# A change to a kernel

A Trainium2 kernel in Tile. Each change is traced through the code before it is run; then its result is given, and at the end why.

## The inputs

From the reference program:

~~~python
D_MODEL = 2048
BATCH = 1
SEQ = 256
DEPTH = 1
HEAD_DIM = 128
MOBA_HEADS = D_MODEL // (2 * HEAD_DIM)
MOBA_BLOCK = 256
MOBA_TOPK = 3
MOBA_Q_CHUNK = 64
DIFF_HEADS = D_MODEL // (4 * HEAD_DIM)
DIFF_V_DIM = 2 * HEAD_DIM
DIFF_Q_BLOCK = 128
ROT_DIM = HEAD_DIM // 4
ROPE_THETA = 500000.0
D_FF = 4 * D_MODEL
PLE_DIM = 256
NORM_EPS = 1e-6
MOBA_WIDTH = MOBA_HEADS * HEAD_DIM
DIFF_QK_WIDTH = DIFF_HEADS * 2 * HEAD_DIM
DIFF_V_WIDTH = DIFF_HEADS * DIFF_V_DIM
IN_WIDTH = 3 * MOBA_WIDTH + 2 * DIFF_QK_WIDTH + DIFF_V_WIDTH + 2 * D_MODEL
kernel_name = "hybrid_moba_diffattn_gated_block"
F32 = jnp.float32
_drawn_inputs = setup_inputs
def setup_inputs(seed: int = 0) -> dict:
    key = jax.random.key(seed)
    ks = jax.random.split(key, 24)
    n = lambda k_, shape, s: jax.random.normal(k_, shape, F32) * s
    gain = lambda k_, dim: 1.0 + 0.02 * jax.random.normal(k_, (DEPTH, dim), F32)
    return {
        "x": n(ks[0], (BATCH, SEQ, D_MODEL), 1.0),
        "p": n(ks[1], (DEPTH, BATCH, SEQ, PLE_DIM), 1.0),
        "w_in": n(ks[2], (DEPTH, D_MODEL, IN_WIDTH), D_MODEL ** -0.5),
        "w_br_moba": n(ks[3], (DEPTH, MOBA_WIDTH, D_MODEL), MOBA_WIDTH ** -0.5),
        "w_br_diff": n(ks[4], (DEPTH, DIFF_V_WIDTH, D_MODEL), DIFF_V_WIDTH ** -0.5),
        "w_out": n(ks[5], (DEPTH, D_MODEL, D_MODEL), D_MODEL ** -0.5),
        "lambda_q1": n(ks[6], (DEPTH, HEAD_DIM), 0.1),
        "lambda_k1": n(ks[7], (DEPTH, HEAD_DIM), 0.1),
        "lambda_q2": n(ks[8], (DEPTH, HEAD_DIM), 0.1),
        "lambda_k2": n(ks[9], (DEPTH, HEAD_DIM), 0.1),
        "diff_subln_g": gain(ks[10], DIFF_V_DIM),
        "g_mix_pre": gain(ks[11], D_MODEL),
        "g_mix_post": gain(ks[12], D_MODEL),
        "w_up": n(ks[13], (DEPTH, D_MODEL, D_FF), D_MODEL ** -0.5),
        "w_down": n(ks[14], (DEPTH, D_FF, D_MODEL), D_FF ** -0.5),
        "g_mlp_pre": gain(ks[15], D_MODEL),
        "g_mlp_post": gain(ks[16], D_MODEL),
        "w_ple_proj": n(ks[17], (DEPTH, PLE_DIM, D_MODEL), PLE_DIM ** -0.5),
        "w_ple_gate": n(ks[18], (DEPTH, D_MODEL, D_MODEL), D_MODEL ** -0.5),
        "g_ple_pre": gain(ks[19], D_MODEL),
        "g_ple_post": gain(ks[20], D_MODEL),
    }
def setup_inputs(seed=0):
    import zlib
    import numpy as np
    out = dict(_drawn_inputs(seed))
    spreads = {}
    factors = {'diff_subln_g': 4.232,
     'g_mix_post': 4.345,
     'g_mlp_pre': 13.602,
     'g_mlp_post': 19.779,
     'g_ple_pre': 34.001,
     'g_ple_post': 26.587}
    for name, (base, spread) in spreads.items():
        noise = np.random.default_rng([zlib.crc32(name.encode()), seed]).standard_normal(out[name].shape)
        drawn = base * np.exp(spread * noise) if base else spread * noise
        out[name] = __import__('jax').numpy.asarray(drawn.astype(out[name].dtype))
    for name, factor in factors.items():
        out[name] = (out[name] * factor).astype(out[name].dtype)
    return out
~~~

## The kernel

This version passes the check below.

~~~python
import math
from collections import deque
from contextlib import ExitStack
import numpy as np
import concourse.bass as bass
import concourse.tile as tile
from concourse import mybir
from concourse._compat import with_exitstack
F32 = mybir.dt.float32
F32R = mybir.dt.float32r
I32 = mybir.dt.int32
AF = mybir.ActivationFunctionType
ALU = mybir.AluOpType
AX = mybir.AxisListType
PSUM = bass.MemoryType.PSUM
P = 128
T = 256
D = 2048
NT = D // P
DFF = 8192
PLE = 256
HD = 128
ROT = 32
HALF = 16
THETA = 500000.0
EPS = 1e-6
CW = 512
KT = 2
LAMBDA_INIT = 0.8 - 0.6 * math.exp(-0.3 * 0)
SCALE = HD ** -0.5
NEG = -3.0e38
NB = 7
NRAW = 4
AHEAD = 5
WAIT = (4, 6)
POOLN = (2, 1, 2, 1, 2, 1, 2, 1)
C_ID = 0
C_MASK = 128
C_COS = 384
C_SIN = 448
C_END = 512
def shape_constants():
    c = np.zeros((P, C_END), np.float32)
    c[:, C_ID:C_ID + P] = np.eye(P, dtype=np.float32)
    i = np.arange(P)
    c[:, C_MASK + P:C_MASK + 2 * P] = np.where(i[None, :] <= i[:, None], np.float32(0), np.float32(NEG))
    inv = np.float32(1.0) / np.power(np.float32(THETA), np.arange(HALF, dtype=np.float32) * np.float32(2.0) / np.float32(ROT))
    ang = np.arange(T, dtype=np.float32)[:, None] * inv.astype(np.float32)[None, :]
    cos, sin = np.cos(ang).astype(np.float32), np.sin(ang).astype(np.float32)
    for m in range(2):
        r = slice(m * P, (m + 1) * P)
        c[:, C_COS + m * ROT:C_COS + (m + 1) * ROT] = np.concatenate([cos[r], cos[r]], 1)
        c[:, C_SIN + m * ROT:C_SIN + (m + 1) * ROT] = np.concatenate([-sin[r], sin[r]], 1)
    return c
class Chunk:
    def __init__(self, w, kts, col, src, lead=0, trail=0):
        self.w, self.kts, self.col, self.src = w, kts, col, src
        self.post = self.hook = self.ahead = None
        self.pool = {}
        self.fine = len(kts) == 2
        n = len(kts) // KT
        self.subs = [kts[i * KT:(i + 1) * KT] for i in range(n)]
        both = [(s, m) for s in range(lead, n - trail) for m in range(2)]
        self.order = [(s, 0) for s in range(lead)] + [(s, 1) for s in range(lead)] + both
        self.order += [(s, m) for m in range(2) for s in range(n - trail, n)]
@with_exitstack
def tile_hybrid_block(ctx: ExitStack, tc: tile.TileContext, a, out: bass.AP):
    nc = tc.nc
    pe, act, dve = nc.tensor, nc.scalar, nc.vector
    x_d = a["x"][0]
    p_d = a["p"][0, 0]
    w_in, w_bm, w_bd, w_out = a["w_in"][0], a["w_br_moba"][0], a["w_br_diff"][0], a["w_out"][0]
    w_up, w_down, w_pp, w_pg = a["w_up"][0], a["w_down"][0], a["w_ple_proj"][0], a["w_ple_gate"][0]
    cst = ctx.enter_context(tc.tile_pool(name="cst", bufs=1))
    wp = ctx.enter_context(tc.tile_pool(name="wp", bufs=1))
    tp = ctx.enter_context(tc.tile_pool(name="tp", bufs=1))
    sm = ctx.enter_context(tc.tile_pool(name="sm", bufs=4))
    ps = ctx.enter_context(tc.tile_pool(name="ps", bufs=1, space=PSUM))
    ctx.enter_context(tc.manual_schedule())
    def aux(name):
        return ps.tile([P, 512], F32, name=name, tag="aux", bufs=4)
    con = cst.tile([P, C_END], F32, name="con")
    ident = con[:, C_ID:C_ID + P]
    mask = con[:, C_MASK:C_MASK + 2 * P]
    gT = [cst.tile([P, NT], F32, name=f"gT{i}") for i in range(3)]
    gr = [cst.tile([NT, P], F32, name=f"gr{i}") for i in range(3)]
    lamv = cst.tile([P, 4, HD], F32, name="lamv")
    gsub = cst.tile([P, 2 * HD], F32, name="gsub")
    lam = cst.tile([P, 1], F32, name="lam")
    nc.sync.dma_start(con[:, 0:P], a["consts"][:, 0:P])
    nc.sync.dma_start(gr[0], a["g_mix_pre"][0].rearrange("(k p) -> k p", p=P))
    def load_small():
        for i, g in ((1, "g_mlp_pre"), (2, "g_ple_pre")):
            nc.sync.dma_start(gr[i], a[g][0].rearrange("(k p) -> k p", p=P))
        nc.sync.dma_start(con[:, P:C_END], a["consts"][:, P:C_END])
        for i, n in enumerate(("lambda_q1", "lambda_k1", "lambda_q2", "lambda_k2")):
            nc.sync.dma_start(lamv[:, i, :], a[n][0:1, :].to_broadcast([P, HD]))
        nc.sync.dma_start(gsub, a["diff_subln_g"][0:1, :].to_broadcast([P, 2 * HD]))
    def setup_gain(i):
        g_ps = aux("g_ps")
        pe.transpose(g_ps[:, 0:NT], gr[i], ident[0:NT, 0:NT])
        dve.tensor_copy(gT[i], g_ps[:, 0:NT])
    def setup_lambda():
        lp = sm.tile([P, 2, HD], F32, name="lp", bufs=1)
        lv = lamv.rearrange("p (a b) d -> p a b d", b=2)
        dve.tensor_mul(lp, lv[:, :, 0, :], lv[:, :, 1, :])
        ls = sm.tile([P, 2], F32, name="ls", bufs=1)
        dve.tensor_reduce(ls, lp, AX.X, ALU.add)
        le = sm.tile([P, 2], F32, name="le", bufs=1)
        act.activation(le, ls, AF.Exp)
        nl = sm.tile([P, 1], F32, name="nl", bufs=1)
        dve.tensor_sub(nl, le[:, 1:2], le[:, 0:1])
        dve.tensor_scalar(lam, nl, -LAMBDA_INIT, None, op0=ALU.add)
        dve.tensor_scalar(gsub, gsub, 1.0 - LAMBDA_INIT, None, op0=ALU.mult)
    def rstd(ss, n, out_ap, tag):
        w = ss.shape[-1]
        v = sm.tile([P, w], F32, name="v", tag=f"v{tag}", bufs=2)
        dve.tensor_scalar(v, ss, 1.0 / n, EPS, op0=ALU.mult, op1=ALU.add)
        yi = sm.tile([P, w], I32, name="yi", tag=f"yi{tag}", bufs=2)
        dve.tensor_scalar(yi, v.bitcast(I32), 1, None, op0=ALU.logical_shift_right)
        y = sm.tile([P, w], F32, name="y", tag=f"y{tag}", bufs=2)
        dve.tensor_scalar(y.bitcast(I32), yi, -1.0, 1597463007.0, op0=ALU.mult, op1=ALU.add)
        dve.tensor_scalar(v, v, -0.5, None, op0=ALU.mult)
        t = sm.tile([P, w], F32, name="t", tag=f"t{tag}", bufs=2)
        for i in range(3):
            if w == 1:
                dve.tensor_scalar(t, v, y, y, op0=ALU.mult, op1=ALU.mult)
            else:
                dve.tensor_mul(t, y, y)
                dve.tensor_mul(t, t, v)
            dve.scalar_tensor_tensor(out_ap if i == 2 else y, t, 1.5, y, op0=ALU.add, op1=ALU.mult)
    class Tbuf:
        def __init__(self, tag, name):
            self.t = [tp.tile([P, 4, 2, T], F32R, name=f"{name}{i}", tag=tag, bufs=4) for i in range(4)]
            self.hi = [t[:, :, 0, :] for t in self.t]
            self.lo = [t[:, :, 1, :] for t in self.t]
        def get(self, kt, m):
            g, j = divmod(kt, 4)
            s = slice(m * P, (m + 1) * P)
            return self.hi[g][:, j, s], self.lo[g][:, j, s]
        def both(self, kt):
            return self.t[kt // 4][:, kt % 4].rearrange("p a t -> p (a t)")
    def split(hi, lo, src):
        act.activation(hi, src, AF.Copy)
        dve.tensor_sub(lo, src, hi.bitcast(F32))
    def turn(src):
        t_ps = aux("t_ps")
        for j in range(4):
            pe.transpose(t_ps[:, j * P:(j + 1) * P], src[:, j * P:(j + 1) * P], ident)
        return t_ps.rearrange("p (j t) -> p j t", j=4)
    def turned(t_ps, dst, kg, m, gain=None):
        s = slice(m * P, (m + 1) * P)
        if gain is not None:
            ug = sm.tile([P, 4, P], F32, name="ug", tag="w2", bufs=4)
            dve.tensor_mul(ug, t_ps, gT[gain][:, 4 * kg:4 * kg + 4].unsqueeze(2).to_broadcast([P, 4, P]))
            t_ps = ug
        split(dst.hi[kg][:, :, s], dst.lo[kg][:, :, s], t_ps)
    chunks = []
    todo = []
    conv = {}
    state = {"conv": 0, "used": 0}
    tasks = deque()
    def convert(i):
        c, s = todo[i]
        kts = c.subs[s]
        n = len(kts)
        raw = wp.tile([P, KT, CW], F32, name="raw", tag="raw", bufs=NRAW)
        k0 = kts[0] * P
        nc.sync.dma_start(raw[:, :n, :], c.w[k0:k0 + n * P, c.col:c.col + CW].rearrange("(k p) c -> p k c", p=P))
        hi = wp.tile([P, KT, CW], F32R, name="whi", tag="whi", bufs=NB)
        lo = wp.tile([P, KT, CW], F32R, name="wlo", tag="wlo", bufs=NB)
        np_ = c.pool.get(s, 0)
        cuts = [slice(j, j + 1) for j in range(n)] if i < 2 else [slice(0, n)]
        for j in cuts:
            act.activation(hi[:, j], raw[:, j], AF.Copy)
        for j in cuts if np_ in (0, n) else [slice(0, np_), slice(np_, n)]:
            eng = nc.gpsimd if j.start < np_ else dve
            eng.tensor_sub(lo[:, j], raw[:, j], hi[:, j].bitcast(F32))
        conv[i] = (hi, lo)
    def ensure(i):
        last = min(i, state["used"] + NB - 1, len(todo) - 1)
        while state["conv"] <= last:
            convert(state["conv"])
            state["conv"] += 1
    def tick():
        for t in list(tasks):
            if next(t, "end") == "end":
                tasks.remove(t)
    def finish(t):
        if t in tasks:
            for _ in t:
                pass
            tasks.remove(t)
    def start(t):
        tasks.append(t)
        return t
    def plan(cs):
        for c in cs:
            c.base = len(todo)
            todo.extend((c, s) for s in range(len(c.subs)))
    def run(c):
        n = len(c.subs)
        acc = [ps.tile([P, CW], F32, name=f"acc{m}", tag="acc", bufs=4) for m in range(2)]
        left = {s: 2 for s in range(n)}
        done = [0, 0]
        for s, m in c.order:
            i = c.base + s
            ensure(i + (c.ahead(s) if c.ahead else AHEAD))
            if c.hook:
                c.hook(s, m)
            hi, lo = conv[i]
            for j, kt in enumerate(c.subs[s]):
                ah, al = c.src.get(kt, m)
                first = done[m] == 0
                done[m] += 1
                last = done[m] == len(c.kts)
                pe.matmul(acc[m], lhsT=ah, rhs=hi[:, j, :], start=first, stop=False)
                pe.matmul(acc[m], lhsT=ah, rhs=lo[:, j, :], start=False, stop=False)
                pe.matmul(acc[m], lhsT=al, rhs=hi[:, j, :], start=False, stop=last)
            left[s] -= 1
            if left[s] == 0:
                del conv[i]
                state["used"] = max(state["used"], i + 1)
            if done[m] == len(c.kts) and c.post:
                c.post(m, acc[m])
            if m == 1 or left[s] or c.fine:
                tick()
    def run_t(c):
        n = len(c.subs)
        acc = [ps.tile([P, 2, T], F32, name=f"acct{q}", tag="acc", bufs=4) for q in range(4)]
        groups = [[0, 1]] + [[i] for i in range(2, n - 2)] + [[n - 2, n - 1]]
        for ss in groups:
            ensure(c.base + ss[0] + AHEAD)
            for q in range(4):
                ws = slice(q * P, (q + 1) * P)
                for s in ss:
                    hi, lo = conv[c.base + s]
                    for j, kt in enumerate(c.subs[s]):
                        mv = c.src.both(kt)
                        first, last = kt == c.kts[0], kt == c.kts[-1]
                        pe.matmul(acc[q].rearrange("p a t -> p (a t)"), lhsT=hi[:, j, ws], rhs=mv, start=first, stop=False)
                        pe.matmul(acc[q][:, 0], lhsT=lo[:, j, ws], rhs=mv[:, 0:T], start=False, stop=last)
                    if q == 3:
                        del conv[c.base + s]
                        state["used"] = c.base + s + 1
                if ss[-1] == n - 1:
                    c.post(q, acc[q])
            for s in ss:
                tick()
    ph1 = ctx.enter_context(ExitStack())
    gp = ph1.enter_context(tc.tile_pool(name="gp", bufs=1))
    ph2 = ph1.enter_context(ExitStack())
    at = ph2.enter_context(tc.tile_pool(name="at", bufs=1))
    uT = Tbuf("A", "u")
    oT = Tbuf("B", "o")
    x_sb = [gp.tile([P, 2, 2, CW], F32, name=f"x{i}", tag="xg", bufs=2) for i in range(2)]
    rs1 = cst.tile([P, 2], F32, name="rs1")
    qT, kT, V = {}, {}, {}
    def post_qk(u, store, name):
        st = at.tile([P, 2, CW], F32, name="st", tag="st", bufs=2)
        def rope():
            r = st.rearrange("p m (h d) -> p m h d", d=HD)
            t1 = at.tile([P, 2, 4, ROT], F32, name="t1", tag="t1", bufs=1)
            t2 = at.tile([P, 2, 4, ROT], F32, name="t2", tag="t2", bufs=1)
            cs = con[:, C_COS:C_COS + 2 * ROT].rearrange("p (m d) -> p m d", m=2).unsqueeze(2)
            sn = con[:, C_SIN:C_SIN + 2 * ROT].rearrange("p (m d) -> p m d", m=2).unsqueeze(2)
            dve.tensor_mul(t1, r[:, :, :, 0:ROT], cs.to_broadcast([P, 2, 4, ROT]))
            dve.tensor_mul(t2[:, :, :, 0:HALF], r[:, :, :, HALF:ROT], sn[:, :, :, 0:HALF].to_broadcast([P, 2, 4, HALF]))
            dve.tensor_mul(t2[:, :, :, HALF:ROT], r[:, :, :, 0:HALF], sn[:, :, :, HALF:ROT].to_broadcast([P, 2, 4, HALF]))
            dve.tensor_add(r[:, :, :, 0:ROT], t1, t2)
            for _ in range(5 if (u, name) == (0, "qT") else 2):
                yield
            dst = at.tile([P, 4, T], F32, name=name, tag=name, bufs=1)
            store[u] = dst
            for m in range(2):
                t_ps = aux("qk_ps")
                for h in range(4):
                    pe.transpose(t_ps[:, h * P:(h + 1) * P], st[:, m, h * HD:(h + 1) * HD], ident)
                yield
                act.activation(dst[:, :, m * P:(m + 1) * P], t_ps.rearrange("p (h t) -> p h t", h=4), AF.Copy)
        def post(m, acc):
            act.activation(st[:, m, :], acc, AF.Copy, scale=rs1[:, m:m + 1])
            if m == 1:
                start(rope())
        return post
    def post_v(u):
        V[u] = at.tile([P, 2, CW], F32, name="V", tag="V", bufs=1)
        def post(m, acc):
            act.activation(V[u][:, m, :], acc, AF.Copy, scale=rs1[:, m:m + 1])
            if m == 1:
                start(attention(u))
        return post
    def attention(u):
        diff = u >= 2
        for _ in range(3):
            yield
        q, k, v = qT[u], kT[u], V[u]
        sums = sm.tile([P, 3, 4], F32, name="sums", tag="sums", bufs=2)
        S = []
        for g in range(3):
            heads = range(4) if g == 0 else range(2 * g - 2, 2 * g)
            n, w = (4, P) if g == 0 else (2, T)
            m = min(g, 1)
            s_ps = aux("s_ps").rearrange("p (h k) -> p h k", h=n)
            for j, h in enumerate(heads):
                pe.matmul(s_ps[:, j, :], lhsT=q[:, h, m * P:(m + 1) * P], rhs=k[:, h, 0:w], start=True, stop=True)
            yield
            sb = at.tile([P, n, w], F32, name=f"S{g}", tag=f"S{g}", bufs=1)
            S.append(sb)
            dve.tensor_add(sb, s_ps, mask[:, T - w:T].unsqueeze(1).to_broadcast([P, n, w]))
            mx = sm.tile([P, 4], F32, name="mx", tag="mx", bufs=2)
            dve.tensor_reduce(mx[:, :n], sb, AX.X, ALU.max)
            nb = sm.tile([P, 4], F32, name="nb", tag="nb", bufs=2)
            dve.tensor_scalar(nb[:, :n], mx[:, :n], -SCALE, None, op0=ALU.mult)
            yield
            for j in range(n):
                act.activation(sb[:, j, :], sb[:, j, :], AF.Exp, bias=nb[:, j:j + 1], scale=SCALE,
                               accum_out=sums[:, g, j:j + 1])
                if j == n // 2 - 1:
                    yield
        yield
        rec = sm.tile([P, 3, 4], F32, name="rec", tag="rec", bufs=2)
        for g in range(3):
            n, w = (4, P) if g == 0 else (2, T)
            dve.reciprocal(rec[:, g, :n], sums[:, g, :n])
            if diff:
                dve.tensor_scalar(rec[:, g, 1:n:2], rec[:, g, 1:n:2], lam, None, op0=ALU.mult)
            dve.tensor_mul(S[g], S[g], rec[:, g, :n].unsqueeze(2).to_broadcast([P, n, w]))
            if diff:
                pr = S[g].rearrange("p (h c) k -> p h c k", c=2)
                dve.tensor_add(pr[:, :, 0, :], pr[:, :, 0, :], pr[:, :, 1, :])
            yield
        yield
        PT = at.tile([P, 4, 3, P], F32, name="PT", tag="PT", bufs=1)
        if diff:
            b0, b1 = aux("p_ps"), aux("p_ps")
            for h in range(2):
                pe.transpose(b0[:, h * P:(h + 1) * P], S[0][:, 2 * h, :], ident)
            for h in range(2):
                for kb in range(2):
                    pe.transpose(b1[:, (2 * h + kb) * P:(2 * h + kb + 1) * P], S[h + 1][:, 0, kb * P:(kb + 1) * P], ident)
            yield
            act.activation(PT[:, 0:2, 0, :], b0[:, 0:2 * P].rearrange("p (h t) -> p h t", h=2), AF.Copy)
            dve.tensor_copy(PT[:, 0:2, 1:3, :], b1.rearrange("p (h b t) -> p h b t", h=2, b=2))
        else:
            b0 = aux("p_ps")
            for h in range(4):
                pe.transpose(b0[:, h * P:(h + 1) * P], S[0][:, h, :], ident)
            yield
            act.activation(PT[:, :, 0, :], b0.rearrange("p (h t) -> p h t", h=4), AF.Copy)
            for g in (1, 2):
                b1 = aux("p_ps")
                for h in range(2):
                    for kb in range(2):
                        pe.transpose(b1[:, (2 * h + kb) * P:(2 * h + kb + 1) * P], S[g][:, h, kb * P:(kb + 1) * P], ident)
                yield
                dve.tensor_copy(PT[:, 2 * g - 2:2 * g, 1:3, :], b1.rearrange("p (h b t) -> p h b t", h=2, b=2))
        yield
        yield
        if not diff:
            for g in range(2):
                o_ps = aux("o_ps").rearrange("p (h t) -> p h t", h=2)
                for j in range(2):
                    h = 2 * g + j
                    pe.matmul(o_ps[:, j, :], lhsT=v[:, 0, h * HD:(h + 1) * HD],
                              rhs=PT[:, h, 0:2, :].rearrange("p b t -> p (b t)"), start=True, stop=False)
                    pe.matmul(o_ps[:, j, P:T], lhsT=v[:, 1, h * HD:(h + 1) * HD], rhs=PT[:, h, 2, :], start=False, stop=True)
                yield
                split(oT.hi[u][:, 2 * g:2 * g + 2, :], oT.lo[u][:, 2 * g:2 * g + 2, :], o_ps)
            return
        ssd = sm.tile([P, 4], F32, name="ssd", tag="ssd", bufs=1)
        o_ps = []
        ob = at.tile([P, 2, 2, T], F32, name="ob", tag="st", bufs=2)
        for m in range(2):
            o = aux("o_ps").rearrange("p (h d) -> p h d", h=2)
            o_ps.append(o)
            for h in range(2):
                vs = slice(h * T, (h + 1) * T)
                pe.matmul(o[:, h, :], lhsT=PT[:, h, m, :], rhs=v[:, 0, vs], start=True, stop=(m == 0))
                if m:
                    pe.matmul(o[:, h, :], lhsT=PT[:, h, 2, :], rhs=v[:, 1, vs], start=False, stop=True)
            yield
            for h in range(2):
                act.activation(ob[:, m, h, :], o[:, h, :], AF.Square, accum_out=ssd[:, 2 * m + h:2 * m + h + 1])
        yield
        rd = sm.tile([P, 4], F32, name="rd", tag="rd", bufs=1)
        rstd(ssd, 2 * HD, rd, "d")
        yield
        for m in range(2):
            for h in range(2):
                dve.scalar_tensor_tensor(ob[:, m, h, :], o_ps[m][:, h, :], rd[:, 2 * m + h:2 * m + h + 1], gsub,
                                         op0=ALU.mult, op1=ALU.mult)
        yield
        yield
        for m in range(2):
            t_ps = turn(ob[:, m].rearrange("p h d -> p (h d)"))
            yield
            turned(t_ps, oT, u, m)
    G = {}
    def post_gate(n, which, pool, early):
        if n not in G:
            G[n] = pool.tile([P, 2, 2, CW], F32, name="G", tag="xg", bufs=2)
        def post(m, acc):
            act.activation(G[n][:, which, m, :], acc, AF.Copy if early else AF.Sigmoid, scale=rs1[:, m:m + 1])
        return post
    mT = None
    at2 = None
    def post_branch(n, which):
        def post(m, acc):
            g = G[n][:, which, m, :]
            dve.tensor_mul(g, acc, g)
            if which == 1:
                dve.tensor_add(g, G[n][:, 0, m, :], g)
                if m == 1:
                    start(mix(n))
        return post
    def mix(n):
        for _ in range(3):
            yield
        for m in range(2):
            t_ps = turn(G[n][:, 1, m, :])
            yield
            turned(t_ps, mT, n, m)
    all_kt = list(range(NT))
    c_in = []
    seq = []
    for u in range(4):
        base = 0 if u < 2 else 3072
        off = (u % 2) * CW
        for j, kind in enumerate("qkv"):
            seq.append(("in", u, kind, base + j * 1024 + off))
    for tag, u, kind, col in seq:
        if kind == "v":
            pre_post = lambda u=u: post_v(u)
        else:
            pre_post = lambda u=u, kind=kind: post_qk(u, qT if kind == "q" else kT, kind + "T")
        c = Chunk(w_in, all_kt, col, uT)
        c.make = pre_post
        c_in.append(c)
    g_ch = {}
    for n in range(4):
        for wh in range(2):
            c = Chunk(w_in, all_kt, 6144 + 2048 * wh + n * CW, uT)
            c.make = lambda n=n, wh=wh: post_gate(n, wh, gp if n < 2 else at2, n < 2)
            g_ch[n, wh] = c
    br = {}
    for n in range(4):
        for wh in range(2):
            c = Chunk(w_bm if wh == 0 else w_bd, list(range(8)), n * CW, None)
            c.make = lambda n=n, wh=wh: post_branch(n, wh)
            br[n, wh] = c
    class Off:
        def __init__(self, t, o):
            self.t, self.o = t, o
        def get(self, kt, m):
            return self.t.get(kt + self.o, m)
    for n in range(4):
        br[n, 0].src = Off(oT, 0)
        br[n, 1].src = Off(oT, 8)
    order1 = c_in + [g_ch[n, wh] for n in range(4) for wh in range(2)] + [br[n, wh] for n in range(4) for wh in range(2)]
    o_ch = [Chunk(w_out, all_kt, n * CW, None, trail=6 if n == 3 else 0) for n in range(4)]
    pp_ch = [Chunk(w_pp, [0, 1], n * CW, None) for n in range(4)]
    up_ch = [Chunk(w_up, all_kt, n * CW, None, lead=6 if n == 0 else 0) for n in range(16)]
    dn_ch = [[Chunk(w_down, [16 * g + k for k in range(NT)], n * CW, None,
                    trail=6 if (g, n) == (3, 3) else 0) for n in range(4)] for g in range(4)]
    pg_ch = [Chunk(w_pg, all_kt, n * CW, None, lead=6 if n == 0 else 0, trail=6 if n == 3 else 0) for n in range(4)]
    order2 = list(o_ch) + pp_ch[:2]
    for g in range(4):
        order2 += up_ch[4 * g:4 * g + 4] + dn_ch[g]
    order2 += pp_ch[2:] + pg_ch
    for c in (pp_ch[0], pp_ch[1], pp_ch[2], pp_ch[3]):
        c.pool = {0: 2}
    for c in (up_ch[0], pg_ch[0]):
        c.pool = {i: POOLN[i] for i in range(8)}
    plan(order1 + order2)
    ss1 = sm.tile([P, 2, 4], F32, name="ss1", bufs=1)
    def load_x(kg):
        nc.sync.dma_start(x_sb[kg // 2][:, kg % 2], x_d[:, kg * CW:(kg + 1) * CW].rearrange("(m p) c -> p m c", p=P))
    xt = {}
    def first(s, m):
        kg = (s + 1) // 2
        if s % 2 == 0:
            if m and kg < 3:
                xt.update({mm: turn(x_sb[(kg + 1) // 2][:, (kg + 1) % 2, mm]) for mm in range(2)})
            if m and kg < 2:
                load_x(kg + 2)
            junk = at.tile([P, CW], F32, name="junk", tag="t1", bufs=1)
            act.activation(junk, x_sb[kg // 2][:, kg % 2, m], AF.Square, accum_out=ss1[:, m, kg:kg + 1])
        elif kg < 4:
            turned(xt[m], uT, kg, m, 0)
        if (s, m) == (5, 1):
            load_small()
        if (s, m) == (7, 0):
            ss1t = sm.tile([P, 2], F32, name="ss1t", bufs=1)
            dve.tensor_reduce(ss1t, ss1, AX.X, ALU.add)
            rstd(ss1t, D, rs1, "x")
    z = sm.tile([P, P], F32, name="z", tag="w2", bufs=4)
    dve.memset(z, 0.0)
    def warm(n):
        w = aux("warm")
        for i in range(n):
            pe.matmul(w[:, 0:P], lhsT=z, rhs=z, start=True, stop=True)
    load_x(0)
    warm(5)
    setup_gain(0)
    t_ps = [turn(x_sb[0][:, 0, m]) for m in range(2)]
    warm(4)
    turned(t_ps[0], uT, 0, 0, 0)
    ensure(0)
    turned(t_ps[1], uT, 0, 1, 0)
    ensure(1)
    load_x(1)
    c_in[0].hook = first
    c_in[0].ahead = lambda s: 2 if s < 4 else s - 1
    c_in[0].pool = {i: 1 for i in range(2, 8)}
    for c in order1:
        if c is g_ch[2, 0]:
            while tasks:
                tick()
            ph2.close()
            at2 = ph1.enter_context(tc.tile_pool(name="at2", bufs=1))
            for n in range(2):
                for wh in range(2):
                    act.activation(G[n][:, wh], G[n][:, wh], AF.Sigmoid)
        if c is br[0, 0]:
            mT = Tbuf("A", "m")
        c.post = c.make()
        run(c)
        if c is c_in[0]:
            setup_lambda()
            setup_gain(1)
            setup_gain(2)
    def settle(s, m):
        nonlocal b2, h, og, pTh, pTl
        if (s, m) != (4, 0):
            return
        while tasks:
            tick()
        ph1.close()
        b2 = ctx.enter_context(tc.tile_pool(name="b2", bufs=1))
        h = [b2.tile([P, D], F32, name=f"h{m}") for m in range(2)]
        og = [b2.tile([P, D], F32, name=f"og{m}", tag=f"og{m}", bufs=1) for m in range(2)]
        p_sb = sm.tile([P, 2, PLE], F32, name="p_sb", tag="w2", bufs=4)
        nc.sync.dma_start(p_sb, p_d.rearrange("(m p) c -> p m c", p=P))
        pTh = b2.tile([P, 2, T], F32R, name="pTh")
        pTl = b2.tile([P, 2, T], F32R, name="pTl")
        start(turn_p(p_sb))
        o_ch[0].post = post_out(0)
    def turn_p(p_sb):
        for _ in range(7):
            yield
        for i in range(2):
            nc.sync.dma_start(h[i], x_d[i * P:(i + 1) * P, :])
        p_ps = aux("pl_ps")
        for m in range(2):
            for j in range(2):
                pe.transpose(p_ps[:, (j * 2 + m) * P:(j * 2 + m + 1) * P], p_sb[:, m, j * P:(j + 1) * P], ident)
        yield
        split(pTh, pTl, p_ps.rearrange("p (j t) -> p j t", j=2))
    b2 = h = og = pTh = pTl = None
    def bcast(name, n):
        t = b2.tile([P, CW], F32, name="gb", tag="gb", bufs=2)
        nc.sync.dma_start(t, a[name][0:1, n * CW:(n + 1) * CW].to_broadcast([P, CW]))
        return t
    def newstat(name):
        return [sm.tile([P, 4], F32, name=f"{name}{m}", tag=f"{name}{m}", bufs=1) for m in range(2)]
    def sq_acc(src, dst):
        j = sm.tile([P, CW], F32, name="sq", tag="w2", bufs=4)
        act.activation(j, src, AF.Square, accum_out=dst)
    def total_rstd(ss, m, name):
        t = sm.tile([P, 1], F32, name="tot", tag="tot", bufs=2)
        dve.tensor_reduce(t, ss[m], AX.X, ALU.add)
        r = sm.tile([P, 1], F32, name=name, tag=f"{name}{m}", bufs=1)
        rstd(t, D, r, "n")
        return r
    def residual(m, og, ss, dst, gain, name):
        r = total_rstd(ss, m, name)
        t_ps = {}
        def add(kg):
            s = slice(kg * CW, (kg + 1) * CW)
            dve.scalar_tensor_tensor(h[m][:, s], og[m][:, s], r, h[m][:, s], op0=ALU.mult, op1=ALU.add)
        add(0)
        add(1)
        for _ in range(WAIT[m]):
            yield
        for i in range(5):
            if i < 2:
                add(i + 2)
            if i:
                turned(t_ps.pop(i - 1), dst, i - 1, m, gain)
            if i < 4:
                t_ps[i] = turn(h[m][:, i * CW:(i + 1) * CW])
            yield
    def rms_h(keep, name):
        sh = sm.tile([P, 2, 4], F32, name="sh", tag="sh", bufs=1)
        for m in range(2):
            while resid[m] in tasks:
                yield
            for kg in range(4):
                j = sm.tile([P, CW], F32, name="sq", tag="w2", bufs=4)
                act.activation(j, h[m][:, kg * CW:(kg + 1) * CW], AF.Square, accum_out=sh[:, m, kg:kg + 1])
                if kg % 2:
                    yield
        t = sm.tile([P, 2], F32, name="tot2", tag="tot2", bufs=1)
        dve.tensor_reduce(t, sh, AX.X, ALU.add)
        r = sm.tile([P, 2], F32, name=name, tag=name, bufs=1)
        rstd(t, D, r, "n2")
        for m in range(2):
            keep[m] = r[:, m:m + 1]
    u2T = None
    rs2, rs3 = {}, {}
    resid = {}
    ss_o = newstat("sso")
    def post_out(n):
        gb = bcast("g_mix_post", n)
        def post(m, acc):
            s = slice(n * CW, (n + 1) * CW)
            sq_acc(acc, ss_o[m][:, n:n + 1])
            dve.tensor_mul(og[m][:, s], acc, gb)
            if n == 3:
                resid[m] = start(residual(m, og, ss_o, u2T, 1, "r2"))
                if m:
                    start(rms_h(rs2, "rs2"))
        return post
    u2T = Tbuf("B", "u2")
    o_ch[0].hook = settle
    for n, c in enumerate(o_ch):
        c.src = mT
        if n:
            c.post = post_out(n)
        run(c)
    class Pt:
        def get(self, kt, m):
            s = slice(m * P, (m + 1) * P)
            return pTh[:, kt, s], pTl[:, kt, s]
    E = {}
    def post_pp(n):
        pool, tag, bufs = (b2, "E", 2) if n < 2 else (tp, "A", 4)
        E[n] = pool.tile([P, 2, CW], F32, name="E", tag=tag, bufs=bufs)
        def post(m, acc):
            act.activation(E[n][:, m, :], acc, AF.Copy)
        return post
    def run_pp(n):
        c = pp_ch[n]
        c.src, c.post = Pt(), post_pp(n)
        run(c)
    run_pp(0)
    run_pp(1)
    hT = None
    def post_up(n):
        def post(m, acc):
            r = sm.tile([P, CW], F32, name="r", tag="w2", bufs=4)
            act.activation(r, acc, AF.Relu)
            dve.tensor_mul(r, r, r)
            start(up_turn(r, n, m))
        return post
    def up_turn(r, n, m):
        yield
        yield
        t_ps = turn(r)
        yield
        turned(t_ps, hT, n % 4, m)
    def post_up_t(n):
        def post(q, acc):
            if q % 2 == 0:
                post.r = sm.tile([P, 2, T], F32, name="r", tag="w2", bufs=4)
            r = post.r
            act.activation(r[:, q % 2], acc[:, 1], AF.Copy)
            dve.tensor_add(r[:, q % 2], acc[:, 0], r[:, q % 2])
            if q % 2:
                dve.scalar_tensor_tensor(r, r, 0.0, r, op0=ALU.max, op1=ALU.mult)
                split(hT.hi[n % 4][:, q - 1:q + 1], hT.lo[n % 4][:, q - 1:q + 1], r)
        return post
    sq2 = {}
    def square_rs2(m):
        sq2[m] = sm.tile([P, 1], F32, name="sq2", tag=f"sq2{m}", bufs=1)
        dve.tensor_mul(sq2[m], rs2[m], rs2[m])
    ss_f = newstat("ssf")
    def post_dn(g, n):
        gb = bcast("g_mlp_post", n) if g == 3 else None
        def post(m, acc):
            s = slice(n * CW, (n + 1) * CW)
            if g == 0:
                if n == 0:
                    square_rs2(m)
                act.activation(og[m][:, s], acc, AF.Copy, scale=sq2[m])
                return
            dve.scalar_tensor_tensor(og[m][:, s], acc, sq2[m], og[m][:, s], op0=ALU.mult, op1=ALU.add)
            if g == 3:
                sq_acc(og[m][:, s], ss_f[m][:, n:n + 1])
                dve.tensor_mul(og[m][:, s], og[m][:, s], gb)
                if n == 3:
                    resid[m] = start(residual(m, og, ss_f, u3T, 2, "r3"))
                    if m:
                        pg_ch[0].hook = settle_rms(start(rms_h(rs3, "rs3")))
        return post
    def settle_rms(t):
        def hook(s, m):
            if (s, m) == (7, 0):
                finish(t)
        return hook
    u3T = None
    for g in range(4):
        hT = Tbuf("A", f"h{g}")
        for n in range(4):
            c = up_ch[4 * g + n]
            c.src = u2T
            if g == 0 and n == 0:
                c.post = post_up(n)
                run(c)
            else:
                c.post = post_up_t(4 * g + n)
                run_t(c)
        if g == 3:
            u3T = Tbuf("B", "u3")
        for n in range(4):
            c = dn_ch[g][n]
            c.src = type("S", (), {"get": staticmethod(lambda kt, m, b=hT: b.get(kt % NT, m))})
            c.post = post_dn(g, n)
            run(c)
    run_pp(2)
    run_pp(3)
    ss_e = newstat("sse")
    def post_pg(n):
        gb = bcast("g_ple_post", n)
        def post(m, acc):
            s = slice(n * CW, (n + 1) * CW)
            e = E[n][:, m, :]
            act.activation(og[m][:, s], acc, AF.Sigmoid, scale=rs3[m])
            dve.tensor_mul(e, e, og[m][:, s])
            sq_acc(e, ss_e[m][:, n:n + 1])
            dve.tensor_mul(og[m][:, s], e, gb)
            if n == 3:
                r = total_rstd(ss_e, m, "re")
                for kg in range(4):
                    s = slice(kg * CW, (kg + 1) * CW)
                    dve.scalar_tensor_tensor(og[m][:, s], og[m][:, s], r, h[m][:, s], op0=ALU.mult, op1=ALU.add)
                    nc.sync.dma_start(out[0, m * P:(m + 1) * P, s], og[m][:, s])
        return post
    for n, c in enumerate(pg_ch):
        c.src, c.post = u3T, post_pg(n)
        run(c)
    while tasks:
        tick()
_INS = ["x", "p", "w_in", "w_br_moba", "w_br_diff", "w_out", "lambda_q1", "lambda_k1", "lambda_q2", "lambda_k2",
        "diff_subln_g", "g_mix_pre", "g_mix_post", "w_up", "w_down", "g_mlp_pre", "g_mlp_post", "w_ple_proj",
        "w_ple_gate", "g_ple_pre", "g_ple_post"]
def kernel(**inputs):
    import concourse.bacc as _bacc
    from concourse.bass_utils import run_bass_kernel_spmd as _run
    nc = _bacc.Bacc("TRN2", target_bir_lowering=False, num_devices=1)
    arrays, aps = {}, {}
    given = {name: np.ascontiguousarray(inputs[name]) for name in _INS}
    given["consts"] = shape_constants()
    for name, v in given.items():
        arrays[f"in_{name}"] = v
        aps[name] = nc.dram_tensor(f"in_{name}", v.shape, mybir.dt.from_np(v.dtype), kind="ExternalInput").ap()
    out = nc.dram_tensor("out", (1, T, D), F32, kind="ExternalOutput").ap()
    with tile.TileContext(nc) as tc:
        tile_hybrid_block(tc, aps, out)
    r = _run(nc, [arrays], core_ids=[0])
    return r.results[0]["out"]
~~~

## The check

Each version is built for the chip and then run in the instruction-level simulator with its race detector on. The run must end, and the outputs must be finite and agree with the reference within bounds. A version can fail by a data race, a semaphore race, a deadlock, NaN or inf, wrong values, a read of memory that it has not written, or a refusal by the build. The simulator fills memory that was never written with NaN and refuses most reads of bytes that still belong to an earlier tile. Tile gives a tile its slot at its first write; tiles of one tag take their slots in the order in which the code first writes them, while other ready work may be reordered; a deadlock over slots is found when the kernel is built.

## Change 1, to the kernel above

~~~diff
--- before.py
+++ after.py
@@ -484,10 +484,11 @@
                 xt.update({mm: turn(x_sb[(kg + 1) // 2][:, (kg + 1) % 2, mm]) for mm in range(2)})
             if m and kg < 2:
                 load_x(kg + 2)
-            junk = at.tile([P, CW], F32, name="junk", tag="t1", bufs=1)
-            act.activation(junk, x_sb[kg // 2][:, kg % 2, m], AF.Square, accum_out=ss1[:, m, kg:kg + 1])
         elif kg < 4:
             turned(xt[m], uT, kg, m, 0)
+        for k, mm in {3: ((0, m),), 5: ((1, m),), 6: ((2, m),), 7: ((3, 0), (3, 1)) if m == 0 else ()}.get(s, ()):
+            junk = at.tile([P, CW], F32, name="junk", tag="t1", bufs=1)
+            act.activation(junk, x_sb[k // 2][:, k % 2, mm], AF.Square, accum_out=ss1[:, mm, k:k + 1])
         if (s, m) == (5, 1):
             load_small()
         if (s, m) == (7, 0):
@@ -581,11 +582,11 @@
             dve.scalar_tensor_tensor(h[m][:, s], og[m][:, s], r, h[m][:, s], op0=ALU.mult, op1=ALU.add)
         add(0)
         add(1)
-        for _ in range(WAIT[m]):
-            yield
-        for i in range(5):
+        for i in range(WAIT[m]):
+            yield
             if i < 2:
                 add(i + 2)
+        for i in range(5):
             if i:
                 turned(t_ps.pop(i - 1), dst, i - 1, m, gain)
             if i < 4:
@@ -593,9 +594,9 @@
             yield
     def rms_h(keep, name):
         sh = sm.tile([P, 2, 4], F32, name="sh", tag="sh", bufs=1)
+        while resid[0] in tasks or resid[1] in tasks:
+            yield
         for m in range(2):
-            while resid[m] in tasks:
-                yield
             for kg in range(4):
                 j = sm.tile([P, CW], F32, name="sq", tag="w2", bufs=4)
                 act.activation(j, h[m][:, kg * CW:(kg + 1) * CW], AF.Square, accum_out=sh[:, m, kg:kg + 1])
~~~

### Trace

1. The diff by hunk.
 - Hunk 1, `first`: the `junk` Square leaves the even-`s` branch. It now runs at `s` = 3, 5, 6, 7 from a table. It touches ACT, tag `t1` (bufs=1), `x_sb` reads and `ss1[:, mm, k]`.
 - Hunk 2, `residual`: `add(2)` and `add(3)` move from the turning loop into the `WAIT[m]` loop. It touches `og`, `h`, `r` on DVE.
 - Hunk 3, `rms_h`: one wait on both residuals replaces the per-`m` wait. It touches `sh`, tag `w2`, and tick timing.

2. Hunk 1, coverage. `c_in[0]` has lead=0 and trail=0, so its order is (0,0),(0,1),…,(7,0),(7,1). Columns written: s=3 gives k=0 for m=0,1; s=5 gives k=1; s=6 gives k=2; (7,0) gives (3,0) and (3,1); (7,1) gives an empty tuple. The conditional binds to the value for key 7 only. All eight entries of `ss1` are written once.

3. Is any entry written after its reader? `tensor_reduce(ss1t, ss1, …)` runs at (7,0), and the table loop stands above it in the same call. Tile sees eight ACT writes and then a DVE read. `rs1` is then ready before `post(0)` of that iteration, because the hook precedes the matmuls.

4. Is `x_sb` still x when read late? Kg 0,1 live in `x_sb[0]`, kg 2,3 in `x_sb[1]`. `load_x(2)` is issued at (0,1), `load_x(3)` at (2,1), into separate halves. Kg=3 is read at (7,0), after its load. Tag `xg` gets its next tile, `G[0]`, only at `g_ch[0,0]`, many chunks on, so x has ended by then.

5. Tag `t1` with one slot: each `junk` has a single writer and no reader, all on ACT. The rope's `t1` first appears after `post(1)` of `c_in[0]`, past (7,1). No older holder waits on a later instruction, and both uses fit the same slot. At (3,m) `turned` precedes the square, with no shared buffer written by both.

6. Hunk 2, ticks. The first `next` does `add(0)`, `add(1)` and yields; tick 2 does `add(2)`, tick 3 `add(3)`. WAIT is 4 or 6, so both land before the first `turn`, at tick 5 (m=0) or 7 (m=1). The yield count stays WAIT+5, so the transposes and `turned` keep their places. `turn` of kg 2 and 3 follows the add that writes those columns.

7. Are `og` and `h` ready for the earlier adds? All four `og` column groups are written by the posts before `start(residual(…))` at n==3. `h` is loaded by `turn_p`, 7 ticks after (4,0) of `o_ch[0]`, and 16 ticks pass per chunk; the first add comes in `o_ch[3]`. Reading `og` sooner only shortens its hold before a later post overwrites it.

8. Hunk 3: can `finish(t)` spin? `finish` iterates `rms_h` alone, without `tick`, so `while resid[…] in tasks` would never end if a residual remained. Count for r3: `post(1)` of `dn_ch[3][3]` starts `resid[1]`, then one tick; `run_pp(2)` and `run_pp(3)` give 2 each: 5. In `pg_ch[0]` (lead=6) every iteration ticks, since `left[s]` is 1 or m is 1. Before the hook at (7,0) come 6+6+2 = 14. Total 19.

9. `resid[1]` needs 11 yields and ends on tick 12. `resid[0]` started earlier and ends sooner. `tick` walks the tasks in start order, so on tick 12 `resid[1]` is removed before `rms_h` is stepped. `rms_h` then squares on ticks 12 to 15 and ends on tick 16, under 19. `finish` finds it gone, and `rs3` is filled before `post_pg(0)`.

10. For r2 the same count from `o_ch[3]` (trail=6): 1 + 4 from `pp`, ending on the 11th tick of `up_ch[0]`. `rs2` is first read in `post_dn(0,0)`, after the rest of `up_ch[0]` and three `run_t` chunks.

11. Tag `w2` (4 slots): later `rms_h` tiles `j` are each written once by ACT. In the r2 case they precede `post_up`'s `r` at (7,0), the 15th iteration. In the r3 case they precede the `pg` posts. No held tile sits between them. `sh` is fully written (8 columns) before the reduce.

12. No new engine, operand shape or space appears. The riskiest change is the joint wait under `finish`; tick 16 against 19 closes it, as the order in step 3 closes `ss1`. The forecast is that the version passes.

Verdict before the run: it passes the check (chance of passing: 95 in 100).

### Result

The version passed the check.

## Why change 1 passed

A near version read memory that it had not written, or went out of bounds:

~~~text
RuntimeError: Attempt to read data for sbuf tensor rs1_100 (id: 26) accessed memory that's uninitialized
~~~

From that version to this one:

~~~diff
--- before.py
+++ after.py
@@ -487,12 +487,10 @@
         elif kg < 4:
             turned(xt[m], uT, kg, m, 0)
-        if s > 2:
-            k = {3: 0, 5: 1, 6: 2, 7: 3}.get(s)
-            if k is not None:
-                junk = at.tile([P, CW], F32, name="junk", tag="t1", bufs=1)
-                act.activation(junk, x_sb[k // 2][:, k % 2, m], AF.Square, accum_out=ss1[:, m, k:k + 1])
+        for k, mm in {3: ((0, m),), 5: ((1, m),), 6: ((2, m),), 7: ((3, 0), (3, 1)) if m == 0 else ()}.get(s, ()):
+            junk = at.tile([P, CW], F32, name="junk", tag="t1", bufs=1)
+            act.activation(junk, x_sb[k // 2][:, k % 2, mm], AF.Square, accum_out=ss1[:, mm, k:k + 1])
         if (s, m) == (5, 1):
             load_small()
-        if (s, m) == (7, 1):
+        if (s, m) == (7, 0):
             ss1t = sm.tile([P, 2], F32, name="ss1t", bufs=1)
             dve.tensor_reduce(ss1t, ss1, AX.X, ALU.add)
~~~

The easiest place to break is the last sub-block of `c_in[0]`. Its order ends (7,0), (7,1), and 8 sub-blocks of 2 k-tiles bring `done[0]` to 16 at (7,0). There `run` calls `c.post(0, acc[0])`, whose `act.activation(st[:, m, :], acc, AF.Copy, scale=rs1[:, m:m + 1])` reads `rs1`. The write must therefore be issued no later than the hook of (7,0), which `run` calls before that iteration's matmuls and post.

This version keeps `if (s, m) == (7, 0):` and makes that safe with `7: ((3, 0), (3, 1)) if m == 0 else ()`. Both squares of column group 3 are issued in the same hook call, ahead of `tensor_reduce(ss1t, ss1, …)`, so all eight entries of `ss1` exist when it reads them.

The near version squared group 3 for the current `m` only, so its last entry came at (7,1), and its reduce and `rstd` moved there too. `post(0)` at the end of (7,0) then came in program order before any write of `rs1`. The message names `rs1_100` as uninitialised; it does not name the reader, but in the printed code that activation is the only read of `rs1` issued before the hook of (7,1). The rule comes from the code's call order, with the check's refusal of unwritten reads.

On a chip. No chip run of this version is shown, and a pass in the simulator leaves that open.

The trace in hindsight. Step 3 decided it: the table loop stands above the reduce, and "`rs1` is then ready before `post(0)` of that iteration, because the hook precedes the matmuls". The near version's message confirms that this was the sensitive point.

Recounted: `resid[1]` ends on tick 12 and `rms_h` on tick 16, before the 19 ticks that precede `finish`. The pass settles the doubt about `finish` spinning, and the earlier adds, in the simulator.

To carry over. When work that feeds a statistic is deferred inside a per-iteration hook, find the first post that reads the result and check that every contribution and the final write are issued in a hook call before that post, including for the half that finishes first.
